# A change to a kernel

A Trainium2 kernel in Tile. Each change is traced through the code before it is run; then its result is given, and at the end why.

## The inputs

From the reference program:

~~~python
D_MODEL = 1024
BATCH = 1
SEQ = 128
DEPTH = 1
DEC_BATCH = 1
DEC_SEQ = 1024
PAST_LEN = 128
GRID_W = 64
D_INNER = 2 * D_MODEL
D_SSD = D_INNER // 2
D_CM = D_INNER - D_SSD
SSD_HEAD_DIM = 64
N_SSD_HEADS = D_SSD // SSD_HEAD_DIM
N_SSD_GROUPS = 4
D_STATE = 128
D_CONV = 5
SSD_CHUNK = 128
CM_CHUNK = 128
N_CM_HEADS = 8
CM_HEAD_DIM = D_CM // N_CM_HEADS
D_FF = 4 * D_MODEL
N_MOD = 6
EPS = 1e-6
D_XBC = D_SSD + 2 * N_SSD_GROUPS * D_STATE
D_IN_PROJ = D_SSD + D_XBC + 2 * N_SSD_HEADS + 2 * D_CM
SPLITS = (D_SSD, D_SSD + D_XBC, D_SSD + D_XBC + 2 * N_SSD_HEADS, D_SSD + D_XBC + 2 * N_SSD_HEADS + D_CM)
kernel_name = "hybrid_ssd_chunkmlp_diffusion_step"
_first_inputs = setup_inputs
_narrow_inputs = setup_inputs
~~~

The reference program's inputs, by name, type and shape:

~~~text
x_prompt: float32 [1, 128, 1024]
x_sample: float32 [1, 1024, 1024]
state_ssd: float32 [1, 1, 2, 16, 64, 128]
c: float32 [1, 1024]
c_ctx: float32 [1024]
w_ada: float32 [1, 1024, 6144]
b_ada: float32 [1, 6144]
norm1_g: float32 [1, 1024]
w_in: float32 [1, 1024, 5152]
conv_w: float32 [1, 5, 2048]
conv_b: float32 [1, 2048]
dt_bias: float32 [1, 2, 16]
A_log: float32 [1, 2, 16]
d_skip: float32 [1, 16]
ssd_norm_g: float32 [1, 1024]
cm_ln_g: float32 [1, 1024]
cm_ln_b: float32 [1, 1024]
cm_w_s: float32 [1, 8, 128, 128]
cm_b_s: float32 [1, 8, 128]
w_out: float32 [1, 2048, 1024]
norm2_g: float32 [1, 1024]
w_ff1: float32 [1, 1024, 4096]
w_ff2: float32 [1, 4096, 1024]
final_norm_g: float32 [1024]
~~~

## The kernel

This version passes the check below. Parts that the changes do not touch are left out, as marked.

~~~python
from contextlib import ExitStack
import concourse.bass as bass
import concourse.tile as tile
from concourse import mybir
from concourse.masks import make_identity
from concourse._compat import with_exitstack
F32 = mybir.dt.float32
F32R = mybir.dt.float32r
AF = mybir.ActivationFunctionType
ALU = mybir.AluOpType
AX = mybir.AxisListType
P = 128
D = 1024
KD = 8
TP = 128
TS = 1024
T = TP + TS
NT = T // P
SL = 384
NS = T // SL
NH = 16
EPS = 1e-6
DFF = 4096
NV = 352
FB = 2
NEG = -1.0e9
_COLS = [("b_ada", 48), ("norm1_g", 8), ("norm2_g", 8), ("ssd_norm_g", 8), ("final_norm_g", 8), ("conv_b", 16),
         ("cm_ln_g", 8), ("cm_ln_b", 8), ("c", 8), ("c_ctx", 8), ("d_skip", 8), ("conv_w", 80)]
NCOL = sum(n for _, n in _COLS)
N_PM = 4
LAG_CONV = 4
Y_WEIGH = 3
Y_ST1 = 1
Y_ST2 = 2
Y_FWD = 1
Y_CHUNK = 2
Y_ADA = 3
AT_ADA = 27
AT_ROW = 8
FIRST = 7
LAG_MIX = 8
LAG_DECAY = 8
AT_N = (9, 14)
M_W2 = 4
AT_C = (1, 4)
AHEAD = 1
LO_DVE = "z"
MATS_AT = (0, 4, 8)
U_AT = (0, 2, 5, 7, 8)
TB = 288
NQ = T // (2 * TB)
NB = DFF // P // 4 - 1
SLOT = ((0, 3), (1, 2))
BANK = {6: 0, 1: 1, 2: 1, 5: 2, 3: 2, 7: 3, 4: 3}
W_OF = {1: 6, 2: 0, 4: 1, 5: 2, 6: 3, 7: 4, 3: 5}
H_OF = {1: 0, 2: 1, 3: 2, 5: 3, 6: 4, 7: 5, 4: 6}
RAW = ((0,1), (1,0), (0, 1))
W0 = (((0, 2),), ((2, 3), (3, 4)), ((4, 6),), ((6, 8),))
KG = ((0, 3), (3, 6), (6, 8))
def cut(c0, c1):
    if c0 < TP < c1:
        return [(c0, TP, 0), (TP, c1, 1)]
    return [(c0, c1, int(c0 >= TP))]
def parts(s):
    return cut(s * SL, (s + 1) * SL)
def scols(s):
    return slice(s * SL, (s + 1) * SL)
def cc(c):
    return slice(c * P + 4, c * P + 4 + P) if c else slice(0, P)
@with_exitstack
def hybrid_layer(ctx, tc, i, y_out, st_out):
    nc = tc.nc
    PS = bass.MemoryType.PSUM
    PE = mybir.EngineType.PE
    cst = ctx.enter_context(tc.tile_pool(name="cst", bufs=1))
    dr = ctx.enter_context(tc.tile_pool(name="dr", bufs=1, space=bass.MemoryType.DRAM))
    held = ExitStack()
    wp = held.enter_context(tc.tile_pool(name="wp", bufs=2, reuse_waits="tile"))
    hp = held.enter_context(tc.tile_pool(name="hp", bufs=6, reuse_waits="tile"))
    pm = held.enter_context(tc.tile_pool(name="pm", bufs=N_PM, space=PS, reuse_waits="tile"))
    pq = held.enter_context(tc.tile_pool(name="pq", bufs=1, space=PS, reuse_waits="tile"))
    stack = ExitStack()
    pools = {}
    def phase(side="left", **sizes):
        nonlocal stack
        stack.close()
        stack = ExitStack()
        for nm in list(pools):
            if nm not in ("x1", "sq", "hid1"):
                del pools[nm]
        for nm, n in sizes.items():
            pools[nm] = stack.enter_context(tc.tile_pool(name=nm, bufs=n, side=side, reuse_waits="tile"))
    def tl(tag, name, shape, dtype=F32):
        return pools[tag].tile([P] + list(shape), dtype, tag=tag, name=name)
    def big(name, shape, dtype=F32):
        return tl("b", name, shape, dtype)
    def med(name, shape=(SL,)):
        return tl("m", name, shape)
    def hpair(name):
        return tuple(hp.tile([P, KD, SL], F32R, tag="h", name=f"{name}{x}") for x in "hl")
    def mps(name="acc", w=SL):
        return pm.tile([P, 512], F32, tag="acc", name=name)[:, :w]
    def bank(tag, name, shape):
        return pq.tile([P] + list(shape), F32, tag=tag, name=name, bufs={"tp": 2, "S": 1, "y": 5 - N_PM}[tag])
    xT_d = dr.tile([NS, P, KD, SL], F32, name="xT_d")
    mix_d = dr.tile([P, KD, T], F32, name="mix_d")
    xc_d = [dr.tile([P, T], F32, name=f"xc_d{k}") for k in range(KD)]
    y_d = [dr.tile([P, 2, T], F32, name=f"y_d{g}") for g in range(4)]
    yz_d = [dr.tile([P, T], F32, name=f"yz_d{k}") for k in range(KD)]
    ycm_d = [dr.tile([P, T], F32, name=f"ycm_d{k}") for k in range(KD)]
    sq_d = dr.tile([P, T], F32, name="sq_d")
    arow_d = dr.tile([NT, 32, P], F32, name="arow_d")
    x1_d = dr.tile([P, KD, T], F32, name="x1_d")
    hid_d = [dr.tile([NQ, 7, P, 2, 2, TB], F32, name=f"hid_d{n}") for n in range(NB)]
    end_d = [[dr.tile([P, 2, 2, TB], F32, name=f"end_d{t}{n}") for n in range(2)] for t in range(2 * NQ)]
    vec = cst.tile([P, NCOL], F32, name="vec")
    nc.sync.dma_start(vec, i["vec"])
    eps_t = cst.tile([P, 1], F32, name="eps_t")
    nc.vector.memset(eps_t, EPS)
    ones = cst.tile([P, P], F32, name="ones")
    nc.vector.memset(ones, 1.0)
    ident = cst.tile([P, P], F32, name="ident")
    make_identity(nc, ident)
    off = {}
    r0 = 0
    for nm, n in _COLS:
        off[nm] = (r0, n)
        r0 += n
    def vcols(nm):
        return vec[:, off[nm][0]:off[nm][0] + off[nm][1]]
    def vcol(nm, k):
        return vec[:, off[nm][0] + k:off[nm][0] + k + 1]
    modT = cst.tile([P, 48, 2], F32, name="modT")
    gain1 = cst.tile([P, KD, 2], F32, name="gain1")
    gain2 = cst.tile([P, KD, 2], F32, name="gain2")
    g_half = cst.tile([P, KD], F32, name="g_half")
    dtr, lcol, wst, atot = (cst.tile([P, NT, 32], F32, name=nm) for nm in ("dtr", "lcol", "wst", "atot"))
    def split(hi, lo, src, lo_eng):
        nc.scalar.copy(hi, src)
        lo_eng.tensor_tensor(out=lo, in0=src, in1=hi.bitcast(F32), op=ALU.subtract)
    def wtile(src, name, tag="w", lo_eng=None):
        if tag == "w":
            raw = wp.tile([P, KD, P], F32, tag="raw", name=name + "r", bufs=2)
            hi, lo = (wp.tile([P, KD, P], F32R, tag="w", name=name + x, bufs=4) for x in "hl")
        else:
            raw = tl(tag + "r", name + "r", (KD, P))
            hi, lo = (tl(tag, name + x, (KD, P), F32R) for x in "hl")
        nc.sync.dma_start(raw, src)
        split(hi, lo, raw, lo_eng or nc.gpsimd)
        return hi, lo
    def product(ps, w, act, beside=None):
        wh, wl = w
        ah, al = act
        n = 0
        for k in range(KD):
            for a, b in ((wh, ah), (wh, al), (wl, ah)):
                nc.tensor.matmul(ps, a[:, k, :], b[:, k, :], start=n == 0, stop=n == 3 * KD - 1)
                n += 1
                if beside and n % KD == 0:
                    beside()
    def rms_factor(reds, name):
        w = reds[0].shape[-1]
        ps = mps(name + "p", w)
        for n, r in enumerate(reds):
            nc.tensor.matmul(ps, ones, r, start=n == 0, stop=n == len(reds) - 1)
        rs = med(name + "s", (w,))
        nc.scalar.activation(rs, ps, AF.Sqrt, bias=eps_t, scale=1.0 / D)
        nc.vector.reciprocal(rs, rs)
        return rs
    def modulate(xk, s, gain, sh0, hs, rs, ks=range(KD)):
        c0 = s * SL
        for a, b, v in parts(s):
            r = slice(a - c0, b - c0)
            for k in ks:
                o = med("hn")[:, :b - a]
                nc.vector.scalar_tensor_tensor(out=o, in0=xk[k][:, r], scalar=gain[:, k, v:v + 1], in1=rs[:, r],
                                               op0=ALU.mult, op1=ALU.mult)
                nc.scalar.activation(hs[0][:, k, r], o, AF.Identity, bias=modT[:, sh0 + k, v:v + 1])
                nc.vector.scalar_tensor_tensor(out=hs[1][:, k, r], in0=o, scalar=modT[:, sh0 + k, v:v + 1],
                                               in1=hs[0][:, k, r].bitcast(F32), op0=ALU.add, op1=ALU.subtract)
    phase("right", b=14, vg=4, m=4, xm=2, wa=2, ws=2, tab=1, cond=1, am=1)
    tab = tl("tab", "tab", (320,))
    nc.sync.dma_start(tab, i["sincos"])
    cw = cst.tile([P, 80], F32, name="cw")
    nc.vector.tensor_scalar(out=cw, in0=vcols("conv_w"), scalar1=0.5, scalar2=None, op0=ALU.mult)
    cbh = cst.tile([P, 16], F32, name="cbh")
    nc.vector.tensor_scalar(out=cbh, in0=vcols("conv_b"), scalar1=0.5, scalar2=None, op0=ALU.mult)
    nc.vector.tensor_scalar(out=g_half, in0=vcols("ssd_norm_g"), scalar1=0.5, scalar2=None, op0=ALU.mult)
    cv = tl("cond", "cond", (KD, 32))
    nc.vector.memset(cv, 0.0)
    for v, nm in ((0, "c_ctx"), (1, "c")):
        th = cst.tile([P, KD], F32, name=f"th{v}")
        nc.scalar.activation(th, vcols(nm), AF.Tanh, scale=0.5)
        nc.vector.scalar_tensor_tensor(out=th, in0=th, scalar=1.0, in1=vcols(nm), op0=ALU.add, op1=ALU.mult)
        nc.vector.tensor_scalar(out=cv[:, :, v], in0=th, scalar1=0.5, scalar2=None, op0=ALU.mult)
    loaded = {}
    def first_ada(q):
        ps = bank("y", "adaps", (256,))
        for n in range(KD // 2):
            wa = big("wa", (2, 2, 256))
            loaded[q] = nc.sync.dma_start(wa, i["w_ada1"][q, n]).ins
            for e in range(2):
                for j in range(2):
                    c = 2 * j + e
                    nc.tensor.matmul(ps[32 * c:32 * c + 32, :], cv[:, 2 * n + e, :], wa[:, e, j, :], start=n == 0,
                                     stop=n == KD // 2 - 1, tile_position=(0, 32 * c), skip_group_check=True)
            if n < KD // 2 - 1:
                yield
        am = tl("am", "am", (256,))
        nc.scalar.copy(am, ps)
        tq = bank("tp", "tq", (2, P))
        for k in range(2):
            nc.tensor.transpose(tq[:, k, :], am[:, k * P:(k + 1) * P], ident)
        tq = tq.rearrange("p k (j e v) -> p e j k v", j=2, e=2)
        ks = slice(2 * q, 2 * q + 2)
        o = modT[:, 0:16, :].rearrange("p (j k) v -> p j k v", j=2)[:, :, ks, :]
        b = vcols("b_ada")[:, 0:16].rearrange("p (j k) -> p j k", j=2)[:, :, ks].unsqueeze(3).to_broadcast([P, 2, 2, 2])
        nc.vector.tensor_tensor(out=o, in0=tq[:, 0, :, :, 0:2], in1=b, op=ALU.add)
        nc.vector.tensor_tensor(out=o, in0=tq[:, 1, :, :, 0:2], in1=o, op=ALU.add)
        nc.vector.scalar_tensor_tensor(out=gain1[:, ks, :], in0=o[:, 1], scalar=1.0,
                                       in1=vcols("norm1_g")[:, ks].unsqueeze(2).to_broadcast([P, 2, 2]), op0=ALU.add, op1=ALU.mult)
        yield
    def ada(r):
        ps = bank("S", "adaps", (512,))
        for k in range(KD):
            for j2 in range(2):
                wa = tl("wa", "wa", (D,)) if j2 else wp.tile([P, D], F32, tag="raw", name="wa", bufs=2)
# ... lines 228 to 234 left out
        am = wp.tile([P, 512], F32, tag="raw", name="am", bufs=2)
# ... lines 236 to 246 left out
    def mkgain(g, sc0, nm):
        for v in range(2):
            nc.vector.scalar_tensor_tensor(out=g[:, :, v], in0=modT[:, sc0:sc0 + 8, v], scalar=1.0,
                                           in1=vcols(nm), op0=ALU.add, op1=ALU.mult)
    def place(x, k, s, eng):
        for a, b, v in parts(s):
            if v == 0:
                continue
            o = x[:, a - s * SL:b - s * SL].rearrange("p (r c) -> p r c", c=64)
            r0, r1 = (a - TP) // 64, (b - TP) // 64
            if k < 4:
                pos = tab[:, k * 16 + r0:k * 16 + r1].unsqueeze(2).to_broadcast([P, r1 - r0, 64])
            else:
                pos = tab[:, 64 * (k - 3):64 * (k - 2)].unsqueeze(1).to_broadcast([P, r1 - r0, 64])
            eng.tensor_tensor(out=o, in0=o, in1=pos, op=ALU.add)
    def square(x, acc):
        sq = med("sq")
        nc.scalar.activation(sq, x, AF.Square)
        if acc is not None:
            nc.vector.tensor_tensor(out=sq, in0=sq, in1=acc, op=ALU.add)
        return sq
    def first_norm(s):
        acc = None
        if s < 2:
            x = hp.tile([P, KD, SL], F32, tag="h", name=f"x{s}")
# ... lines 272 to 293 left out
    def wv_tiles(n):
        for a, b in KG:
            if n == 0 and a < 6:
                wv.append([wp.tile([P, 3, NV], F32R, tag="w", name="wv" + x, bufs=4) for x in "hl"])
            else:
                wv.append([big("wv" + x, (3, NV), F32R) for x in "hl"])
    def load_wv(n, pieces, eng=nc.gpsimd):
        for a, b in pieces:
            wh, wl = wv[3 * n + a // 3]
            r = slice(a % 3, a % 3 + b - a)
            raw = tl("wa", "vraw", (3, NV)) if RAW[n][a % len(RAW[n])] else wp.tile([P, 3, NV], F32, tag="raw", name="vraw", bufs=2)
            raw = raw[:, :b - a, :]
            d = nc.sync.dma_start(raw, i["w_v"][n, :, a:b, :])
            split(wh[:, r, :], wl[:, r, :], raw, eng)
        return d.ins
# ... lines 309 to 313 left out
    def spawn(gen, delay, kind=0):
        work.append([clock[0] + delay, gen, kind])
    def tick():
        clock[0] += 1
        for kind in (0, 1, 2):
            for w in sorted((w for w in work if w[2] == kind), key=lambda w: w[0]):
                if w[0] > clock[0]:
                    break
                d = next(w[1], 0)
                if d == 0:
                    work.remove(w)
                    break
                w[0] = clock[0] + abs(d)
                if d > 0:
                    break
    def wait_for(key):
        while key not in done:
            yield -1
    def v_products(n, k, js, pss, s):
        for j, ps in zip(js, pss):
            tt = slice(j * P, (j + 1) * P)
            a, b = h[s][0][:, k, tt], h[s][1][:, k, tt]
            wh, wl = (x[:, k % 3, :] for x in wv[3 * n + k // 3])
            for e, (x, w) in enumerate(((a, wh), (a, wl), (b, wh))):
                nc.tensor.matmul(ps[:, :NV], x, w, start=k == e == 0, stop=k == KD - 1 and e == 2)
            clock[1] += 3
            if clock[1] >= KD:
                clock[1] -= KD
                tick()
    early_ps = [[mps("vps") for _ in range(3)], [bank("S", "vps", (NV,)), bank("tp", "vps", (NV,)), mps("vps")]]
    row = cst.tile([P, 64 + NH], F32, name="row")
# ... lines 345 to 370 left out
    def row_sums():
        for q in range(2):
            ps = bank("tp", "rps", (4, P))
            nc.tensor.matmul(ps, ones, wsT[:, 4 * q:4 * q + 4, :], start=True, stop=True)
            for j in range(4):
                k = 4 * q + j
                nc.vector.scalar_tensor_tensor(out=bsb[:, k, :], in0=ps[:, j, :], scalar=vcol("cm_ln_b", k),
                                               in1=bsb[:, k, :], op0=ALU.mult, op1=ALU.add)
            yield 3
    def x_stores():
        for s, x in ((0, xk), (1, x1[0])):
            for k in range(KD):
                nc.sync.dma_start(xT_d[s, :, k, :], x[k])
    def next_norm(s, xk, acc):
        rs = rms_factor([acc], "n")
        modulate(xk, s, gain1, 0, h[s], rs)
        yield 1
    def later_ada():
        yield from ada(1)
        yield from ada(2)
        mkgain(gain2, 32, "norm2_g")
    def mix(s, vgs):
        mv = wp.tile([P, 3, 2], F32, tag="mv", name="mv")
        for j in range(3):
            st6 = wp.tile([P, 2, 6], F32, tag="st6", name="st6")
# ... lines 396 to 398 left out
        rstd = wp.tile([P, 3], F32, tag="rstd", name="rstd")
        nc.scalar.activation(rstd, mv[:, :, 1], AF.Sqrt, bias=eps_t)
        nc.vector.reciprocal(rstd, rstd)
        for j in range(3):
            nc.vector.tensor_scalar(out=vgs[j], in0=vgs[j], scalar1=mv[:, j, 0:1], scalar2=rstd[:, j:j + 1],
                                    op0=ALU.subtract, op1=ALU.mult)
        yield LAG_MIX
        for j in range(3):
            t, vg = 3 * s + j, vgs[j]
            mx = vg.rearrange("p (k q) -> p k q", q=P)
            for q in range(2):
                ps = bank("y" if q else "tp", "cps", (4, P))
                for e in range(4):
                    k = 4 * q + e
                    nc.tensor.matmul(ps[:, e, :], vg[:, k * P:(k + 1) * P], wsT[:, k, :], start=True, stop=True)
                for e in range(4):
                    k = 4 * q + e
# ... lines 416 to 419 left out
    def decay_rates():
        A, t0, t1, t2 = (x.rearrange("p c h -> p (c h)") for x in (dtr, wst, atot, lcol))
        nc.vector.tensor_scalar(out=t0, in0=A, scalar1=-1.0, scalar2=None, op0=ALU.mult)
        nc.vector.tensor_tensor(out=t0, in0=t0, in1=A, op=ALU.min)
        nc.scalar.activation(t1, t0, AF.Exp)
        nc.vector.tensor_scalar(out=t0, in0=t1, scalar1=2.0, scalar2=None, op0=ALU.add)
        nc.vector.reciprocal(t0, t0)
# ... lines 427 to 436 left out
        nc.vector.tensor_tensor(out=t2, in0=t2, in1=A, op=ALU.min)
        nc.scalar.activation(row[:, 32:64], row[:, 32:64], AF.Exp)
        nc.vector.scalar_tensor_tensor(out=atot, in0=wst, scalar=-1.0,
                                       in1=row[:, 32:64].unsqueeze(1).to_broadcast([P, NT, 32]), op0=ALU.mult, op1=ALU.mult)
        tri = med("tri", (2, P))
        for d, sg in ((0, 1), (1, -1)):
            nc.gpsimd.affine_select(out=tri[:, d, :], in_=ones, pattern=[[sg, P]], base=0, channel_multiplier=-sg,
                                    compare_op=ALU.is_ge, fill=0.0)
        yield LAG_DECAY
        def dirs(t, d):
            return t.rearrange("p c (g d e) -> p (c g) d e", d=2, e=4)[:, :, d, :]
        for d in range(2):
            ps = bank("tp", "aps", (4 * NT, 4))
            nc.tensor.matmul(ps, tri[:, d, :], dirs(atot, d), start=True, stop=True)
            nc.vector.tensor_copy(dirs(dtr, d), ps)
            yield 1
        ps = bank("y", "tps", (NT, 32))
        nc.tensor.matmul(ps, ones, atot, start=True, stop=True)
        dec = med("dec")[:, :NT * 32].rearrange("p (c h) -> p c h", h=32)
        nc.vector.tensor_tensor(out=dec, in0=ps, in1=dtr, op=ALU.subtract)
        nc.scalar.activation(dec, dec, AF.Exp)
        nc.vector.tensor_tensor(out=wst, in0=dec, in1=wst, op=ALU.mult)
        nc.scalar.activation(atot, ps, AF.Exp)
        nc.vector.tensor_tensor(out=lcol, in0=lcol, in1=dtr, op=ALU.subtract)
        yield 2
        for c0 in range(0, NT, 3):
            ps = bank("tp", "arp", (3, P))
            for c in range(3):
                nc.tensor.transpose(ps[:32, c, :], dtr[:, c0 + c, :], ident)
            arw = med("arw", (3, P))
            nc.vector.tensor_copy(arw[:32], ps[:32])
            nc.sync.dma_start(arow_d[c0:c0 + 3].rearrange("c h t -> h c t"), arw[:32])
            yield 2
    stream = []
# ... lines 471 to 476 left out
    for s in range(NS):
        vgs = [tl("vg", "vg", (D,)) for _ in range(3)]
        if s + 1 < NS:
            if s:
                h.append(hpair(f"h{s + 1}"))
            with tc.issue_after(latest):
                spawn(next_norm(s + 1, *(first_norm(s + 1) if s else x1)), AT_N[s])
        if s == 0:
            with tc.issue_after(latest):
                x_stores()
        for n in range(3):
            early = s == 0 and n < 2
            for js in ((0, 1, 2),) if early else ((0,), (1,), (2,)):
                pss = early_ps[n] if early else [mps("vps")]
                for k in [k for m, k in todo if m == n] if early else range(KD):
                    v_products(n, k, js, pss, s)
                for j, ps in zip(js, pss):
                    t = 3 * s + j
                    if n == 0:
                        nc.vector.tensor_tensor(out=dtr[:, t, :], in0=ps[:, 0:32], in1=row[:, 0:32], op=ALU.add)
                        nc.scalar.activation(vgs[j][:, 0:NV - 32], ps[:, 32:NV], AF.Gelu_apprx_tanh)
                    else:
                        nc.scalar.activation(vgs[j][:, n * NV - 32:(n + 1) * NV - 32], ps[:, 0:NV], AF.Gelu_apprx_tanh)
            if s == NS - 1 and n == 0:
                spawn(decay_rates(), 0)
        spawn(mix(s, vgs), 0)
    wn = wtile(i["w_in"][stream[0][2]], "wi")
    first = []
    for s in range(NS):
        first.append(mps("ips"))
        product(first[s], wn, h[s], tick)
    while work:
        tick()
    phase("right", xtm=1, mask=1, st=6, M=3, xw=1, xs=6, hf=2, yo=2, cb=1, H=2, B=2, cv=4, xp=2, m=2)
    mask = tl("mask", "mask", (2, P))
    nc.gpsimd.memset(mask, 0.0)
    for d, sg in ((0, 1), (1, -1)):
        nc.gpsimd.affine_select(out=mask[:, d, :], in_=mask[:, d, :], pattern=[[sg, P]], base=0, channel_multiplier=-sg,
                                compare_op=ALU.is_ge, fill=NEG)
    class Group:
        xtm = None
        n_x = 0
    def conv(kind, g, m, xp):
        acc = tl("cv", "cv", (1156,))
        nc.scalar.activation(acc, xp[:, 0:1156], AF.Identity, bias=cbh[:, m:m + 1], scale=cw[:, m:m + 1])
        yield 1
        for k in range(1, 5):
            nc.vector.scalar_tensor_tensor(out=acc, in0=xp[:, k:k + 1156], scalar=cw[:, 16 * k + m:16 * k + m + 1],
                                           in1=acc, op0=ALU.mult, op1=ALU.add)
            yield 1
        nc.scalar.activation(xp[:, 0:1156], acc, AF.Tanh)
        nc.vector.scalar_tensor_tensor(out=acc, in0=xp[:, 0:1156], scalar=1.0, in1=acc, op0=ALU.add, op1=ALU.mult)
        G = groups[g]
        if kind == "B":
            G.BT = acc
            spawn(b_tail(G, g), LAG_CONV)
        elif kind == "C":
            G.CT = acc
            spawn(c_tail(G, g), LAG_CONV)
        else:
            nc.sync.dma_start(xc_d[m][:, 0:TP], acc[:, 0:TP])
# ... lines 538 to 541 left out
    def totm(src, put, gap):
        for c0 in range(0, NT, 4):
            n = min(4, NT - c0)
            ps = bank("tp", "tmp", (4, P))
            for c in range(n):
                nc.tensor.transpose(ps[:, c, :], src[:, cc(c0 + c)], ident)
            put(c0, c0 + n, ps[:, :n, :])
            yield gap
    def b_tail(G, g):
        if g:
            yield from wait_for(("states", g - 1))
        G.Bh, G.Bl = (tl("B", "B" + x, (NT, P), F32R) for x in "hl")
        def put(a, b, ps):
            nc.scalar.copy(G.Bh[:, a:b, :], ps)
            nc.vector.tensor_tensor(out=G.Bl[:, a:b, :], in0=ps, in1=G.Bh[:, a:b, :].bitcast(F32), op=ALU.subtract)
        yield from totm(G.BT, put, 1)
    def c_tail(G, g):
        if g:
            yield from wait_for(("scan", g - 1))
        G.cb = tl("cb", "cb", (NT, P))
        for c0 in range(0, NT, 4):
            n = min(4, NT - c0)
            ps = bank("tp", "cbp", (4, P))
            for c in range(n):
                nc.tensor.matmul(ps[:, c, :], G.BT[:, cc(c0 + c)], G.CT[:, cc(c0 + c)], start=True, stop=True)
            nc.scalar.copy(G.cb[:, c0:c0 + n, :], ps[:, :n, :])
            yield 1
    def x_tail(G, g, e, src):
        if g:
            yield from wait_for(("scan", g - 1))
        if G.xtm is None:
            G.xtm = tl("xtm", "xtm", (NT, 256))
        def put(a, b, ps):
            nc.scalar.copy(G.xtm[:, a:b, e * P:(e + 1) * P], ps)
        yield from totm(src, put, 1)
        G.n_x += 1
        if G.n_x == 2:
            done.add(("x", g))
    def heads(t):
        return t.rearrange("p (h q) -> p h q", q=64)
    def scan(g, G):
        def wcol(t, c, d):
            a = 8 * g + 4 * d
            return t[:, c, a:a + 4].unsqueeze(2).to_broadcast([P, 4, 64])
        yield from wait_for(("x", g))
        Ht = [tl("H", "H", (4, 256)) for _ in range(2)]
        Hb = [Ht[c // 4][:, c % 4, :] for c in range(8)]
        Hf = tl("hf", "Hf", (256,))
        nc.sync.dma_start(Hf, i["state"][g, :, 0, :])
        nc.sync.dma_start(Hb[7], i["state"][g, :, 1, :])
        def weigh(c, d):
            xw = tl("xw", "xw", (256,))
            nc.vector.tensor_tensor(out=heads(xw), in0=heads(G.xtm[:, c, :]), in1=wcol(wst, c, d), op=ALU.mult)
            xh, xl = (tl("xs", "xw" + x, (256,), F32R) for x in "hl")
            split(xh, xl, xw, nc.vector)
            return xh, xl
        def state(c, w, ps):
            xh, xl = w
            for n, (a, b) in enumerate(((G.Bh, xh), (G.Bh, xl), (G.Bl, xh))):
                nc.tensor.matmul(ps, a[:, c, :], b, start=n == 0, stop=n == 2)
        def decay(d, c, a, b):
            nc.gpsimd.tensor_tensor(out=heads(b), in0=heads(a), in1=wcol(atot, c, d), op=ALU.mult)
        def mats(c):
            ap = tl("st", "ap", (8, P))
            nc.sync.dma_start(ap, arow_d[c, 8 * g:8 * g + 8, :].partition_broadcast(P))
            ea = None
            if c:
                ea = tl("st", "ea", (8, P))
                nc.scalar.activation(ea, ap, AF.Exp)
                nc.gpsimd.tensor_tensor(out=ea, in0=ea, in1=G.CT[:, cc(c)].unsqueeze(1).to_broadcast([P, 8, P]), op=ALU.mult)
            nc.vector.tensor_tensor(out=ap.rearrange("p (d e) i -> p d e i", d=2), in0=ap.rearrange("p (d e) i -> p d e i", d=2),
                                    in1=mask.unsqueeze(2).to_broadcast([P, 2, 4, P]), op=ALU.add)
            for e in range(8):
                nc.scalar.activation(ap[:, e, :], ap[:, e, :], AF.Exp, bias=lcol[:, c, 8 * g + e:8 * g + e + 1])
            M = tl("M", "M", (4, P))
            nc.vector.tensor_tensor(out=M, in0=ap[:, 0:4], in1=ap[:, 4:8], op=ALU.add)
            nc.gpsimd.tensor_tensor(out=M, in0=M, in1=G.cb[:, c, :].unsqueeze(1).to_broadcast([P, 4, P]), op=ALU.mult)
            return M, ea
        todo = [(0, 0), (0, 1)] + [(c, 1) for c in range(8, 1, -1)]
        todo += [(c, 0) for c in range(1, 8)]
        ws = [weigh(*todo[n]) for n in range(AHEAD)]
        def weighed(n):
            if n + AHEAD < len(todo):
                ws.append(weigh(*todo[n + AHEAD]))
            return ws[n]
        decay(1, 8, Hb[7], Hb[6])
        yield Y_WEIGH
        ps = None
        nxt = []
        for n, (c, d) in enumerate(todo[:9]):
            if n % 2 == 0:
                ps = bank("S", "Sps", (2, 256))
            state(c, weighed(n), ps[:, n % 2, :])
            if n == 1:
                so = tl("st", "so", (2, 256))
                nc.vector.tensor_copy(so, ps)
                nc.sync.dma_start(st_out[g], so)
            elif n > 1:
                nc.vector.tensor_tensor(out=Hb[c - 2], in0=Hb[c - 2], in1=ps[:, n % 2, :], op=ALU.add)
                if c > 2:
                    decay(1, c - 1, Hb[c - 2], Hb[c - 3])
            if n in MATS_AT:
                nxt.append(mats(len(nxt)))
            yield Y_ST1 if n % 2 == 0 else Y_ST2
        yield 2
        Hn = tl("hf", "Hf", (256,))
        decay(0, 1, Hf, Hn)
        for c in range(NT):
            M, ea = nxt.pop(0)
            if 0 < c < 8:
                ps = bank("S", "Sps", (2, 256))
                state(c, weighed(8 + c), ps[:, 0, :])
                nc.vector.tensor_tensor(out=Hn, in0=Hn, in1=ps[:, 0, :], op=ALU.add)
                if c == 7:
                    done.add(("states", g))
                yield Y_FWD
            if c + len(MATS_AT) < NT:
                nxt.append(mats(c + len(MATS_AT)))
            yp = bank("y", "yp", (2, P))
            for e in range(2):
                ops = []
                for j in range(2):
                    hd = 2 * e + j
                    hc = slice(hd * 64, hd * 64 + 64)
                    o = [(G.xtm[:, c, hc], M[:, hd, :])]
                    if c:
                        o += [(Hb[c - 1][:, hc], ea[:, 4 + hd, :]), (Hf[:, hc], ea[:, hd, :])]
                    ops.append(o)
                n = len(ops[0])
                for q in range(n):
                    for j in range(2):
                        a, b = ops[j][q]
                        nc.tensor.matmul(yp[64 * j:64 * j + 64, e, :], a, b, start=q == 0, stop=q == n - 1,
                                         tile_position=(0, 64 * j), skip_group_check=True)
            yt = tl("yo", "yt", (2, P))
            nc.scalar.copy(yt, yp)
            nc.sync.dma_start(y_d[g][:, :, c * P:(c + 1) * P], yt)
            if 0 < c < 8:
                Hf = Hn
                if c < 7:
                    Hn = tl("hf", "Hf", (256,))
                    decay(0, c + 1, Hf, Hn)
            yield Y_CHUNK
        done.add(("scan", g))
    groups = [Group() for _ in range(4)]
    sqa = None
    for n, (kind, g, m) in enumerate(stream):
        w = wn
        if n + 1 < len(stream):
            wn = wtile(i["w_in"][stream[n + 1][2]], "wi", lo_eng=nc.vector if kind in LO_DVE else nc.gpsimd)
        if kind in "BCx":
            xp = tl("xp", "xp", (1160,))
            nc.gpsimd.memset(xp[:, 0:2], 0.0)
            nc.gpsimd.memset(xp[:, 130:134], 0.0)
            nc.gpsimd.memset(xp[:, 1158:1160], 0.0)
        elif kind == "u":
            mxt = tl("xp", "mxt", (T,))
            nc.sync.dma_start(mxt, mix_d[:, g, :])
        else:
            while ("scan", max(g // 2, 2)) not in done:
                tick()
            yt = tl("xp", "yt", (T,))
            nc.sync.dma_start(yt, y_d[g // 2][:, g % 2, :])
            xt = tl("cv", "xt", (T,))
            nc.sync.dma_start(xt, xc_d[g])
            nc.vector.scalar_tensor_tensor(out=yt, in0=xt, scalar=vcol("d_skip", g), in1=yt, op0=ALU.mult, op1=ALU.add)
            if sqa is None:
                sqa = tl("cv", "sqa", (T,))
        for s in range(NS):
            cs = scols(s)
# ... lines 712 to 716 left out
            if kind in "BCx":
                for a, b, v in parts(s):
                    o = a + 2 if v == 0 else a + 6
                    nc.scalar.copy(xp[:, o:o + b - a], ps[:, a - s * SL:b - s * SL])
            elif kind == "u":
                gu = med("gu")
                nc.scalar.activation(gu, ps, AF.Gelu_apprx_tanh)
                nc.vector.tensor_tensor(out=mxt[:, cs], in0=mxt[:, cs], in1=gu, op=ALU.mult)
            else:
                th = med("th")
                nc.scalar.activation(th, ps, AF.Tanh, scale=0.5)
                nc.vector.scalar_tensor_tensor(out=th, in0=th, scalar=1.0, in1=ps, op0=ALU.add, op1=ALU.mult)
                nc.vector.tensor_tensor(out=yt[:, cs], in0=yt[:, cs], in1=th, op=ALU.mult)
                sq = sqa[:, cs] if g == 0 else med("sq4")
                nc.scalar.activation(sq, yt[:, cs], AF.Square)
                if g:
                    nc.gpsimd.tensor_tensor(out=sqa[:, cs], in0=sqa[:, cs], in1=sq, op=ALU.add)
        if kind in "BCx":
            spawn(conv(kind, g, m, xp), 0, 2)
        elif kind == "u":
            nc.sync.dma_start(ycm_d[g], mxt)
        else:
            nc.sync.dma_start(yz_d[g], yt)
    nc.sync.dma_start(sq_d, sqa)
    region.close()
    stack.close()
    pools.clear()
    pools["sq"] = held.enter_context(tc.tile_pool(name="sq", bufs=2, reuse_waits="tile"))
    pools["x1"] = ctx.enter_context(tc.tile_pool(name="x1", bufs=KD, side="right", reuse_waits="tile"))
    phase("right", a0=2, m=5, rsy=1, w2=4, w2r=2)
    x1 = [tl("x1", "x1", (T,)) for k in range(KD)]
    for k in range(KD):
        nc.sync.dma_start(x1[k].rearrange("p (s t) -> p s t", t=SL), xT_d[:, :, k, :].rearrange("s p t -> p s t"))
    def add_scaled(ps, m, cols, g0):
        for a, b, v in cut(cols.start, cols.stop):
            nc.vector.scalar_tensor_tensor(out=x1[m][:, a:b], in0=ps[:, a - cols.start:b - cols.start],
                                           scalar=modT[:, g0 + m, v:v + 1], in1=x1[m][:, a:b], op0=ALU.mult, op1=ALU.add)
    def out_product(half, m, slices, acts, w):
        for s in slices:
            ps = mps("ops")
            product(ps, w, acts[s])
            add_scaled(ps, m, scols(s), 16)
            if half == 0:
                sumsq(s, xs1[s][m])
    def cm_acts(s, pair):
        ah, al = pair
        for k in range(KD):
            ld = med("ld")
            nc.sync.dma_start(ld, ycm_d[k][:, scols(s)])
            split(ah[:, k, :], al[:, k, :], ld, nc.vector)
        return pair
    def ssd_acts(s, pair):
        ah, al = pair
        for k in range(KD):
            ld = med("ld")
            nc.sync.dma_start(ld, yz_d[k][:, scols(s)])
            nc.gpsimd.tensor_tensor(out=ld, in0=ld, in1=rs_y[:, scols(s)], op=ALU.mult)
            nc.scalar.activation(ah[:, k, :], ld, AF.Copy, scale=g_half[:, k:k + 1])
            nc.vector.scalar_tensor_tensor(out=al[:, k, :], in0=ld, scalar=g_half[:, k:k + 1], in1=ah[:, k, :].bitcast(F32),
                                           op0=ALU.mult, op1=ALU.subtract)
        return pair
    def a0pair(name):
        return tuple(tl("a0", name + x, (KD, SL), F32R) for x in "hl")
    acts = [cm_acts(0, a0pair("c0"))]
    rs_y = tl("rsy", "rs_y", (T,))
    for s0, slices in enumerate(((0,), (1, 2))):
        for m in range(KD):
            out_product(1, m, slices, acts, wtile(i["w_out"][1, m], "wo", "w2" if m % 2 and (s0 or m > M_W2) else "w", nc.vector if m % 2 else nc.gpsimd))
            if s0 == 0 and m in AT_C:
                acts.append(cm_acts(len(acts), hpair(f"c{len(acts)}")))
                if len(acts) == NS:
                    nc.sync.dma_start(rs_y, sq_d)
            if 0 in slices and m >= KD - NS:
                s = m - KD + NS
                r = rs_y[:, scols(s)]
                ps = mps("rps")
                nc.tensor.matmul(ps, ones, r, start=True, stop=True)
                nc.scalar.activation(r, ps, AF.Sqrt, bias=eps_t, scale=0.25 / D)
                nc.vector.reciprocal(r, r)
    xs1 = [[x1[k][:, scols(s)] for k in range(KD)] for s in range(NS)]
    sums = {}
    def sumsq(key, x, eng=nc.vector):
        if key not in sums:
            sums[key] = tl("sq", "red", (x.shape[-1],))
            nc.scalar.activation(sums[key], x, AF.Square)
        else:
            sq = med("sq", (x.shape[-1],))
            nc.scalar.activation(sq, x, AF.Square)
            eng.tensor_tensor(out=sums[key], in0=sums[key], in1=sq, op=ALU.add)
    h2 = []
    def norm2(s):
        rs = rms_factor([sums[s]], "n")
        h2.append(hpair(f"h2{s}"))
        modulate(xs1[s], s, gain2, 24, h2[s], rs)
        for k in range(KD):
            nc.sync.dma_start(x1_d[:, k, scols(s)], x1[k][:, scols(s)])
# ... lines 813 to 818 left out
    phase(rh=2, m=6)
    first = ExitStack()
    pools["r"] = first.enter_context(tc.tile_pool(name="r", bufs=4, side="right", reuse_waits="tile"))
    def ff1(f, put, w=None, slices=range(NS)):
        w = w or wtile(i["w_ff1"][f], "w1")
        for s in slices:
            ps = mps("fps")
            product(ps, w, h2[s])
            put(s, ps)
    def to_blocks(e, R):
        def put(s, ps):
            for t in range(2 * NQ):
                a, b = max(t * TB, s * SL), min((t + 1) * TB, (s + 1) * SL)
                if a < b:
                    nc.scalar.activation(R[t // 2][:, SLOT[e][t % 2], a - t * TB:b - t * TB], ps[:, a - s * SL:b - s * SL], AF.Relu)
        return put
    def combine(R, n, q):
        b11, b21, b22, t1, t2, t3, t4 = (R[:, j, :] for j in range(7))
        nc.scalar.activation(R[:, 0:4, :], R[:, 0:4, :], AF.Square)
        for o, x, y, op in ((t3, b22, t1, ALU.subtract), (t1, t1, b11, ALU.subtract), (t2, t3, b11, ALU.add), (t4, b21, t2, ALU.subtract)):
            nc.gpsimd.tensor_tensor(out=o, in0=x, in1=y, op=op)
        rh = tl("rh", "rh", (7, TB), F32R)
        split(rh, R.bitcast(F32R), R, nc.vector)
        for z, x in enumerate((rh.bitcast(F32), R)):
            nc.sync.dma_start(hid_d[n // 2][q, :, :, n % 2, z, :].rearrange("j p t -> p j t"), x)
    ring = iter(["x1"] * 8 + ["hid1"] * 7 + ["hid2"] * 3 + (["x1"] * 8 + ["hid1"] * 7 + ["hid2"] * 3) * 8)
    def ringed(name, shape, dtype=F32R):
        return tl(next(ring), name, shape, dtype)
    def w2_load(kb, m, place):
        for e in range(2):
            for f, o in ((0, 6), (1, 0)):
                nc.sync.dma_start(place[e][:, o:o + 2, :], i["w_ff2"][4 * kb + 2 * e + f][:, 2 * m:2 * m + 2, :])
    def w2_combine(F):
        a12, a22, s1, s2, s3, s4, a11, a21 = (F[..., j, :] for j in range(8))
        for o, x, y, op in ((s3, a11, a21, ALU.subtract), (s1, a21, a22, ALU.add), (s2, s1, a11, ALU.subtract), (s4, a12, s2, ALU.subtract)):
            nc.gpsimd.tensor_tensor(out=o, in0=x, in1=y, op=op)
    def hidden(kb, q, js):
        out = {}
        for j in js:
            out[j] = ringed("hid", (2, 2, TB))
            nc.sync.dma_start(out[j].bitcast(F32), hid_d[kb][q, H_OF[j]])
        return out
    SOLE, MORE = (1, 7, 5, 6), (2, 4, 3)
    ORDER = [(js, q) for js in (SOLE, MORE) for q in range(NQ)]
    def first_operands():
        F = [ringed("wf", (8, P), F32) for e in range(2)]
        w2_load(0, 0, F)
        yield
        for js, q in ORDER[:2] + [(MORE[:1], 0)]:
            for j in js:
                h_first[q].update(hidden(0, q, (j,)))
                yield
        for e in range(2):
            w2_combine(F[e])
            w_first[0][e], w_first[1][e] = (ringed("w2" + x, (7, P)) for x in "hl")
            split(w_first[0][e], w_first[1][e], F[e][:, 0:7, :], nc.vector)
# ... lines 875 to 877 left out
    for n in range(2 * NB):
        R = [tl("r", "r", (7, TB)) for _ in range(NQ)]
# ... lines 880 to 894 left out
    pools["hid1"] = ctx.enter_context(tc.tile_pool(name="hid1", bufs=7, side="right", reuse_waits="tile"))
    for n in range(4):
        def put(s, ps):
            fa, fh = med("fa"), tl("m", "fh", (SL,), F32R)
            nc.scalar.activation(fa, ps, AF.Relu)
            nc.scalar.activation(fa, fa, AF.Square)
            split(fh, fa.bitcast(F32R), fa, nc.vector)
            for z, x in enumerate((fh.bitcast(F32), fa)):
                for t in range(2 * NQ):
                    a, b = max(t * TB, s * SL), min((t + 1) * TB, (s + 1) * SL)
                    if a < b:
                        nc.sync.dma_start(end_d[t][n // 2][:, n % 2, z, a - t * TB:b - t * TB], x[:, a - s * SL:b - s * SL])
# ... lines 907 to 916 left out
    pf = banks.enter_context(tc.tile_pool(name="pf", bufs=2, space=PS, reuse_waits="tile"))
    phase(wf1=1, wr1=2, x=1, fin=6, hid2=3, wf0=1, wr0=2, acc=8)
    acc = [[tl("acc", "acc", (7, TB)) for _ in range(NQ)] for _ in range(4)]
    def w2_blocks(kb, m):
        F = tl(f"wf{m % 2}", "wf", (2, 8, P))
        w2_load(kb, m, (F[:, 0], F[:, 1]))
        w2_combine(F)
        wh, wl = (tl(f"wr{m % 2}", "w2" + x, (2, 7, P), F32R) for x in "hl")
        for e in range(2):
            split(wh[:, e], wl[:, e], F[:, e, 0:7, :], nc.vector)
        return [[wh[:, 0], wh[:, 1]], [wl[:, 0], wl[:, 1]]]
    def products(ps, js, w, h, first):
        for j in js:
            n = 0
            for e in range(2):
                for wz, hz in ((0, 0), (0, 1), (1, 0)):
                    nc.tensor.matmul(ps[:, BANK[j], :TB], w[wz][e][:, W_OF[j], :], h[j][:, e, hz, :], start=first and n == 0, stop=n == 5,
                                     skip_group_check=True)
                    n += 1
    def evict(o, ps, fresh):
        if fresh:
            return nc.scalar.copy(o, ps).ins
        return nc.vector.tensor_tensor(out=o, in0=o, in1=ps, op=ALU.add).ins
    def slot(m, t):
        return acc[m // 2][t // 2][:, ((4, 5), (6, 3))[m % 2][t % 2], :]
    def assemble(m, q):
        A = acc[m][q]
# ... lines 944 to 947 left out
        nc.sync.dma_start(x[:, 0, :], x1_d[:, 2 * m + 1, c + TB:c + 2 * TB])
        nc.gpsimd.tensor_tensor(out=A[:, 0], in0=A[:, 0], in1=A[:, 1], op=ALU.add)
        nc.gpsimd.tensor_tensor(out=A[:, 3], in0=A[:, 3], in1=A[:, 2], op=ALU.add)
        behind = yield
        with tc.issue_after(behind):
            nc.vector.tensor_tensor(out=A[:, 5:7], in0=A[:, 5:7], in1=A[:, 0:1].to_broadcast([P, 2, TB]), op=ALU.add)
            nc.vector.tensor_tensor(out=A[:, 3], in0=A[:, 3], in1=A[:, 0], op=ALU.add)
        for e in range(2):
            for t in range(2):
                o, t0 = slot(2 * m + e, 2 * q + t), (2 * q + t) * TB
                for a, b, v in cut(t0, t0 + TB):
                    r = slice(a - t0, b - t0)
                    nc.scalar.activation(o[:, r], o[:, r], AF.Copy, scale=modT[:, 40 + 2 * m + e, v:v + 1])
        nc.gpsimd.tensor_tensor(out=A[:, 3:7], in0=A[:, 3:7], in1=x, op=ALU.add)
        yield
    todo = []
    def put_together(behind):
        if todo:
            todo.pop(0).send(behind)
    units = [(kb, m) for kb in range(NB) for m in range(4)]
    w_next = w_first
    for n, (kb, m) in enumerate(units):
        w = w_next
        if n + 1 < len(units):
            w_next = w2_blocks(*units[n + 1])
        if m == 0:
# ... lines 974 to 976 left out
        pss = [pf.tile([P, 4, 512], F32, tag="u", name="ups") for _ in range(NQ)]
        for js, q in ORDER:
            products(pss[q], js, w, hs[q], js is SOLE)
            last = evict(*((acc[m][q][:, 0:4, :], pss[q][:, 0:4, :TB]) if js is SOLE else (acc[m][q][:, 4:7, :], pss[q][:, 1:4, :TB])), kb == 0)
            if kb == NB - 1 and (js, q) == ORDER[2]:
                g = assemble(m, 0)
                next(g)
                todo.append(g)
        if kb == NB - 1 and m:
            put_together(last)
    banks.close()
    pl = ctx.enter_context(tc.tile_pool(name="pl", bufs=6, space=PS, reuse_waits="tile"))
    pn = ctx.enter_context(tc.tile_pool(name="pn", bufs=2, space=PS, reuse_waits="tile"))
    ws, fs = [], [[None, None] for t in range(2 * NQ)]
    def f_load(t, n):
        fs[t][n] = ringed("f", (2, 2, TB))
        nc.sync.dma_start(fs[t][n].bitcast(F32), end_d[t][n])
    for n in range(4):
        raw = tl(f"wf{n % 2}", "wl", (KD, P))
        nc.sync.dma_start(raw, i["w_ff2"][4 * NB + n])
        ws.append([ringed("w" + x, (KD, P)) for x in "hl"])
        split(*ws[n], raw, nc.vector)
        if n % 2:
            f_load(0, n // 2)
# ... lines 1001 to 1004 left out
    def final(t, c0, c1, reds):
        cols = slice(c0, c1)
        ps = pn.tile([P, 512], F32, tag="n", name="nps")[:, :c1 - c0]
        for n, r in enumerate(reds):
            nc.tensor.matmul(ps, ones, r[:, cols], start=n == 0, stop=n == len(reds) - 1)
        rs = tl("fin", "rs", (c1 - c0,))
        nc.scalar.activation(rs, ps, AF.Sqrt, bias=eps_t, scale=1.0 / D)
        nc.vector.reciprocal(rs, rs)
        for m in range(KD):
            x = slot(m, t)[:, cols]
            if m not in early:
                nc.vector.scalar_tensor_tensor(out=x, in0=x, scalar=vcol("final_norm_g", m), in1=rs, op0=ALU.mult, op1=ALU.mult)
            else:
                nc.gpsimd.tensor_tensor(out=x, in0=x, in1=rs, op=ALU.mult)
            (nc.scalar if t == 2 * NQ - 1 and m % 2 else nc.sync).dma_start(y_out[m, :, t * TB + c0:t * TB + c1], x)
    behind = None
    for t in range(2 * NQ):
        red = tl("fin", "red", (TB,))
        for m in range(KD):
            ps = pl.tile([P, 512], F32, tag="l", name="lps")[:, :TB]
            k = 0
            for n, (wh, wl) in enumerate(ws):
                for a, z in ((wh, 0), (wh, 1), (wl, 0)):
                    nc.tensor.matmul(ps, a[:, m, :], fs[t][n // 2][:, n % 2, z, :], start=k == 0, stop=k == 11)
                    k += 1
            o = slot(m, t)
            for a, b, v in cut(t * TB, (t + 1) * TB):
                r = slice(a - t * TB, b - t * TB)
                last = nc.vector.scalar_tensor_tensor(out=o[:, r], in0=ps[:, r], scalar=modT[:, 40 + m, v:v + 1], in1=o[:, r],
                                                      op0=ALU.mult, op1=ALU.add).ins
            sq = red if m == 0 else tl("fin", "sq", (TB,))
            nc.scalar.activation(sq, o, AF.Square)
            if 0 < m < KD - 1 or (m and t < 2 * NQ - 1):
                nc.gpsimd.tensor_tensor(out=red, in0=red, in1=sq, op=ALU.add)
            if m in early:
                nc.scalar.activation(o, o, AF.Copy, scale=vcol("final_norm_g", m))
            if t == 0 and m == 0:
                put_together(last)
            if t < 2 and m in (1, 5):
                g = assemble(2 * t + m // 4, 1)
                next(g)
                todo.append(g)
            if t < 2 and m in (3, 7):
                put_together(last)
            if m == 2 and t:
                final(t - 1, 0, TB, [behind])
        behind = red
    for c in range(0, TB, TB // 2):
        final(2 * NQ - 1, c, c + TB // 2, [red, sq])
    stack.close()
def _positions():
    import numpy as np
    nf = D // 4
    omega = (np.float32(1.0) / (np.float32(10000.0) ** (np.arange(nf, dtype=np.float32) / np.float32(nf)))).astype(np.float32)
    ar = np.arange(16, dtype=np.float32)[:, None] * omega
    ac = np.arange(64, dtype=np.float32)[:, None] * omega
    a = np.concatenate([np.sin(ar), np.cos(ar)], 1).astype(np.float32).T.reshape(4, P, 16)
    b = np.concatenate([np.sin(ac), np.cos(ac)], 1).astype(np.float32).T.reshape(4, P, 64)
    return np.concatenate([a.transpose(1, 0, 2).reshape(P, 64), b.transpose(1, 0, 2).reshape(P, 256)], 1)
def _layout(x):
    import numpy as np
    def fcol(a):
        return a.reshape(-1, P).T
    def wcols(w, cols):
        w = w[:, cols].reshape(KD, P, -1, P)
        return w.transpose(2, 1, 0, 3)
    def gde(a):
        return a.reshape(a.shape[:-1] + (2, 4, 4)).swapaxes(-3, -2).reshape(a.shape)
    w = {k: v[0] for k, v in x.items() if k not in ("c_ctx", "final_norm_g")}
    tok = np.concatenate([x["x_prompt"][0], x["x_sample"][0]], 0)
    vecs = {nm: fcol(x[nm] if nm in ("c_ctx", "final_norm_g") else w[nm].reshape(-1)) for nm, _ in _COLS if nm != "d_skip"}
    vecs["d_skip"] = fcol(np.repeat(w["d_skip"], 64))
# ... lines 1077 to 1079 left out
    return {
# ... lines 1081 to 1089 left out
        "w_in": wcols(win, order),
        "w_out": np.stack([wcols(w["w_out"][:D], slice(None)), wcols(w["w_out"][D:], slice(None))]),
        "w_ff1": wcols(w["w_ff1"], slice(None)),
        "w_ff2": w["w_ff2"].reshape(DFF // P, P, KD, P),
        "sincos": _positions(),
    }
_OUTS = [("y", (KD, P, T)), ("state", (4, P, 512))]
def kernel(**inputs):
# ... lines 1098 to 1104 left out
    for name, a in _layout({k: _np.asarray(v) for k, v in inputs.items()}).items():
        a = _np.ascontiguousarray(a)
        arrays[f"in_{name}_dram"] = a
        args[name] = nc.dram_tensor(f"in_{name}_dram", a.shape, _mybir.dt.from_np(a.dtype), kind="ExternalInput").ap()
    outs = [nc.dram_tensor(f"out_{nm}_dram", shape, F32, kind="ExternalOutput").ap() for nm, shape in _OUTS]
# ... lines 1110 to 1112 left out
    y = r["out_y_dram"].reshape(D, T).T
    st = r["out_state_dram"].reshape(4, P, 2, 4, 64).transpose(2, 0, 3, 4, 1)
    return (_np.ascontiguousarray(y[:TP])[None], _np.ascontiguousarray(y[TP:])[None],
            _np.ascontiguousarray(st).reshape(1, 1, 2, NH, 64, P))
~~~

## The check

Each version is built for the chip and then run in the instruction-level simulator with its race detector on. The run must end, and the outputs must be finite and agree with the reference within bounds. A version can fail by a data race, a semaphore race, a deadlock, NaN or inf, wrong values, a read of memory that it has not written, or a refusal by the build. The simulator fills memory that was never written with NaN and refuses most reads of bytes that still belong to an earlier tile. Tile gives a tile its slot at its first write; tiles of one tag take their slots in the order in which the code first writes them, while other ready work may be reordered; a deadlock over slots is found when the kernel is built.

## Change 1, to the kernel above

~~~diff
--- before.py
+++ after.py
@@ -101,7 +101,7 @@
     def mps(name="acc", w=SL):
         return pm.tile([P, 512], F32, tag="acc", name=name)[:, :w]
     def bank(tag, name, shape):
-        return pq.tile([P] + list(shape), F32, tag=tag, name=name, bufs={"tp": 2, "S": 1, "y": 5 - N_PM}[tag])
+        return pq.tile([P] + list(shape), F32, tag=tag, name=name, bufs={"tp": 1, "S": 1, "y": 2}[tag])
     xT_d = dr.tile([NS, P, KD, SL], F32, name="xT_d")
     mix_d = dr.tile([P, KD, T], F32, name="mix_d")
     xc_d = [dr.tile([P, T], F32, name=f"xc_d{k}") for k in range(KD)]
@@ -507,7 +507,7 @@
         product(first[s], wn, h[s], tick)
     while work:
         tick()
-    phase("right", xtm=1, mask=1, st=6, M=3, xw=1, xs=6, hf=2, yo=2, cb=1, H=2, B=2, cv=4, xp=2, m=2)
+    phase("right", xtm=1, mask=1, st=4, M=3, ea=4, xs=6, hf=2, yo=2, cb=1, H=2, B=2, cv=4, xp=2, m=2)
     mask = tl("mask", "mask", (2, P))
     nc.gpsimd.memset(mask, 0.0)
     for d, sg in ((0, 1), (1, -1)):
@@ -590,10 +590,12 @@
         nc.sync.dma_start(Hf, i["state"][g, :, 0, :])
         nc.sync.dma_start(Hb[7], i["state"][g, :, 1, :])
         def weigh(c, d):
-            xw = tl("xw", "xw", (256,))
-            nc.vector.tensor_tensor(out=heads(xw), in0=heads(G.xtm[:, c, :]), in1=wcol(wst, c, d), op=ALU.mult)
             xh, xl = (tl("xs", "xw" + x, (256,), F32R) for x in "hl")
-            split(xh, xl, xw, nc.vector)
+            for e in range(4):
+                q, x = slice(64 * e, 64 * e + 64), 8 * g + 4 * d + e
+                nc.scalar.activation(xh[:, q], G.xtm[:, c, q], AF.Copy, scale=wst[:, c, x:x + 1])
+                nc.vector.scalar_tensor_tensor(out=xl[:, q], in0=G.xtm[:, c, q], scalar=wst[:, c, x:x + 1], in1=xh[:, q].bitcast(F32),
+                                               op0=ALU.mult, op1=ALU.subtract)
             return xh, xl
         def state(c, w, ps):
             xh, xl = w
@@ -606,9 +608,10 @@
             nc.sync.dma_start(ap, arow_d[c, 8 * g:8 * g + 8, :].partition_broadcast(P))
             ea = None
             if c:
-                ea = tl("st", "ea", (8, P))
-                nc.scalar.activation(ea, ap, AF.Exp)
-                nc.gpsimd.tensor_tensor(out=ea, in0=ea, in1=G.CT[:, cc(c)].unsqueeze(1).to_broadcast([P, 8, P]), op=ALU.mult)
+                ea = tl("ea", "ea", (4, P))
+                for j in range(2):
+                    nc.sync.dma_start(ea[64 * j:64 * j + 64], arow_d[c, 8 * g + j:8 * g + 8:2, :].partition_broadcast(64))
+                nc.scalar.activation(ea, ea, AF.Exp)
             nc.vector.tensor_tensor(out=ap.rearrange("p (d e) i -> p d e i", d=2), in0=ap.rearrange("p (d e) i -> p d e i", d=2),
                                     in1=mask.unsqueeze(2).to_broadcast([P, 2, 4, P]), op=ALU.add)
             for e in range(8):
@@ -659,22 +662,21 @@
                 nxt.append(mats(c + len(MATS_AT)))
             yp = bank("y", "yp", (2, P))
             for e in range(2):
-                ops = []
                 for j in range(2):
                     hd = 2 * e + j
-                    hc = slice(hd * 64, hd * 64 + 64)
-                    o = [(G.xtm[:, c, hc], M[:, hd, :])]
-                    if c:
-                        o += [(Hb[c - 1][:, hc], ea[:, 4 + hd, :]), (Hf[:, hc], ea[:, hd, :])]
-                    ops.append(o)
-                n = len(ops[0])
-                for q in range(n):
-                    for j in range(2):
-                        a, b = ops[j][q]
-                        nc.tensor.matmul(yp[64 * j:64 * j + 64, e, :], a, b, start=q == 0, stop=q == n - 1,
-                                         tile_position=(0, 64 * j), skip_group_check=True)
+                    nc.tensor.matmul(yp[64 * j:64 * j + 64, e, :], G.xtm[:, c, hd * 64:hd * 64 + 64], M[:, hd, :], start=True, stop=True,
+                                     tile_position=(0, 64 * j), skip_group_check=True)
             yt = tl("yo", "yt", (2, P))
             nc.scalar.copy(yt, yp)
+            if c:
+                yq = bank("y", "yq", (2, 2, P))
+                for d, H in ((1, Hb[c - 1]), (0, Hf)):
+                    for e in range(2):
+                        nc.tensor.matmul(yq[:, d, e, :], H[:, e * P:(e + 1) * P], G.CT[:, cc(c)], start=True, stop=True)
+                ed = ea.rearrange("p (d e) i -> p d e i", d=2)
+                nc.vector.tensor_tensor(out=ed, in0=yq, in1=ed, op=ALU.mult)
+                for d in (1, 0):
+                    nc.gpsimd.tensor_tensor(out=yt, in0=yt, in1=ed[:, d], op=ALU.add)
             nc.sync.dma_start(y_d[g][:, :, c * P:(c + 1) * P], yt)
             if 0 < c < 8:
                 Hf = Hn
@@ -1046,7 +1048,7 @@
                 todo.append(g)
             if t < 2 and m in (3, 7):
                 put_together(last)
-            if m == 2 and t:
+            if m == 4 and t:
                 final(t - 1, 0, TB, [behind])
         behind = red
     for c in range(0, TB, TB // 2):
~~~

### Trace

1. The hunks in order.
 (a) `bank`: tag `tp` goes from 2 to 1 PSUM buffer, `y` from 1 to 2, `S` stays 1.
 (b) `phase`: `st` 6 to 4, `xw` dropped, new pool `ea=4`.
 (c) `weigh`: the `xw` staging tile is gone; four 64-column ScalarE/VectorE pairs write `xh`, `xl` from `G.xtm` and `wst`.
 (d) `mats`: `ea` becomes `[P,4,P]`, loaded by two half-partition DMAs from `arow_d`; the `G.CT` multiply is gone.
 (e) chunk loop: only M products go to `yp`; a new `yq` bank takes H by CT, is scaled by `ed` on VectorE, and is added to `yt` on GpSimd.
 (f) `final(t - 1, ...)` moves from m == 2 to m == 4.

2. PSUM space. `pm` holds `N_PM` = 4 banks. `pq` held 2+1+1 = 4 and now holds 1+1+2 = 4. The total is 8 banks, exactly the eight of 2 KiB that the Trainium skill gives per partition. `yq` is 2*2*128*4 = 2048 bytes, one bank.

3. SBUF space. An `st` slot is 8*128*4 = 4096 bytes: 24576 falls to 16384. `xw` frees 1024. `ea` adds 4*2048 = 8192. The net is 1024 bytes less, so the phase still fits.

4. Is one `tp` slot enough in the first phase? `early_ps` asks for `bank("tp", "vps", (NV,))`, and `first_ada` asks for `bank("tp", "tq", (2, P))`. If an n=1 product were written before the last `tq`, that `tq` would wait for `vps`, which waits for its k=7 product, which needs `gain1` from `tq`. The printed loop runs the remaining products from `todo`; which pairs ran earlier, between `first_ada` calls, lies in lines 345 to 370, left out. `W0` names four load groups by k, but its use is left out too. No printed line puts an n=1 product ahead of a `tq`, so this stays a risk and is not established.

5. Later `tp` users in that phase include `row_sums`, `mix` at q=0, `decay_rates`. Suppose `tick` emits `row_sums` inside the n=1 products. Its `rps` queues behind `vps`; `vps` is released by the printed `Gelu_apprx_tanh` reads, which need only `h[0]` and `wv`. Nothing there takes data from `rps`, so no cycle forms through data alone. `mix` takes `tp` then `y`, each read out by its own consumer.

6. `tp` in the scan phase: `b_tail`, `c_tail`, `x_tail`. Each tile is filled and read out by `put` or `nc.scalar.copy(G.cb...)`. A read-out may wait for a `B`, `cb` or `xtm` slot held by the scan of g-1. That scan uses `S` and `y` only, never `tp`, and `wait_for` has its releasing instructions written first. The wait resolves.

7. `weigh`. For c, d: x = 8g+4d+e and q = 64e..64e+63. The old `wcol` used columns 8g+4d to +3, broadcast over 64, so the scales match. `xh` is the product rounded to F32R; `xl` is the product minus `xh`, as before. `scale=wst[:, c, x:x + 1]` is a `[P,1]` pointer operand, which ScalarE takes; the VectorE scalar is fp32 `[P,1]` too. Four e values cover all 256 columns before `state` reads. `xs=6` gives three pairs; with `AHEAD = 1` two are live.

8. `ea` loading. For j=1, g=0 the slice is 1:8:2, rows 1,3,5,7; for j=0 rows 0,2,4,6. Row 8g+4d+2e+j lands at index 2d+e on partitions 64j to 64j+63. The two DMAs fill all 128 partitions before `AF.Exp` reads the whole tile. `arow_d` was written in `decay_rates` for every chunk group c0 = 0,3,6, so all bytes exist.

9. `ea` slots. Chunk 0 makes none. MATS_AT yields chunks 1 and 2; c=0 adds 3; c=1 adds 4 before chunk 1 is consumed: live 1,2,3,4, exactly four. At c=2 chunk 5 takes the slot of chunk 1, whose last reader was the GpSimd add at c=1. At c=5 chunk 8 takes chunk 4's slot, and no more follow. `x_tail` of g+1 waits for `("scan", g)`, so scans do not overlap.

10. `M` and `st`. M is still 3 with a fourth requested before M_c is used. M_{c+3} is a VectorE add waiting for the M_c matmuls; those read `G.xtm` and M_c only and write `yp`, so they do not wait behind it. `st` now carries only `ap` and `so`; both release after their own phase, and four slots suffice.

11. The arithmetic of `yq`. The old term was, for head hd, the sum over n of H[n,q] * ea[i] * CT[n,i]. Since ea[i] does not depend on n, it can be applied after the product. `H[:, e*P:(e+1)*P]` puts head 2e+j on output partitions 64j to 64j+63, which is the half that holds row 2e+j. d=1 pairs with `Hb[c - 1]` and old rows 4+hd; d=0 with `Hf` and rows hd. Both agree. At c=8 `Hf` is the state assigned at c=7 and `Hb[7]` is the loaded one.

12. Bank rules for `yp`, `yq`. Each matmul has start and stop true and its own region. The skill says a starting matmul clears the written bits of its bank and quadrants but keeps data; no later matmul accumulates there, so the four quarters of `yq` survive. All operands are F32, K = 128. The multiply has one PSUM input on VectorE and writes SBUF; GpSimd sees only `yt` and `ed`, both SBUF, as it must.

13. `y` slots. yp(c) is read by `nc.scalar.copy`, yq(c) by the VectorE multiply. Two slots alternate, and neither read waits for a later `y` tile. `yt` is copied, added to twice, then stored; `yo=2` frees after the DMA, with Tile ordering the four accesses.

14. `G.CT` is now read until c=8 instead of by `mats(8)` at c=5. The `cv` slot is held longer. A conv tile of the next group or `xt` may wait for it, but scan g takes no `cv` tile and needs nothing from the next group. As far as data goes, its matmuls can run and release CT. With `sqa` held and CT of group 3 held, two of four slots remain for `xt` and the tails.

15. `final` at m == 4. `behind` is red of t-1, live with the current `red`; `fin=6` leaves four for sq and rs. Each sq is freed by its own add or, at the end, by the last `final`. `final(0)` at t=1 touches q=0 slots; `assemble(..., 1)` at t=1 touches q=1. `final(1)` at t=2 comes after every `put_together`. Only timing moves.

16. Weighing. The printed lines show no certain fault. The riskiest new access in the scan is the read of `ea` by `tensor_tensor(out=ed, in0=yq, in1=ed)`; the two `ea[64 * j:64 * j + 64]` DMAs fill it in the matching head order. The remaining danger is the single `tp` slot against `first_ada`, a build deadlock if unseen lines open the n=1 sum early. A pass is forecast, with deadlock as the second choice.

Verdict before the run: it passes the check (chance of passing: 64 in 100).

### Result

The version deadlocked.

~~~text
DeadlockException: Deadlock detected!
Tile tq_432 (needed by I-433, InstMatmult from kernel.py::213) is waiting for a slot of tag 'tp' of pool 'pq' (bufs=1); all of that tag's slots are held by vps_231.
Tile wvh_603 (needed by I-613, InstTensorCopy from kernel.py::139) is waiting for a slot of tag 'b' of pool 'b' (bufs=14); all of that tag's slots are held by wa_472, wa_487, wa_502, wa_517, wvh_271, wvh_277, wvh_279, wvh_281, wvh_601, wvl_272, wvl_278, wvl_280, wvl_282, wvl_602.
Tile xm_859 (needed by I-860, InstDMACopy from kernel.py::281) is waiting for a slot of tag 'xm' (without tag= or offset=, a tile's tag is its name) of pool 'xm' (bufs=2); all of that tag's slots are held by xm_846, xm_852.
Tile wa_1109 (needed by I-1110, InstDMACopy from kernel.py::229) is waiting for a slot of tag 'raw' of pool 'wp' (bufs=2); all of that tag's slots are held by vraw_615, wa_1046.
Tile wa_1113 (needed by I-1114, InstDMACopy from kernel.py::229) is waiting for a slot of tag 'wa' (without tag= or offset=, a tile's tag is its name) of pool 'wa' (bufs=2); all of that tag's slots are held by vraw_611, wa_1050.
If the tiles on a line above must be live at the same time, raise bufs= for their tag or give some of them another tag.
  line 1112, in kernel: with _tile.TileContext(nc) as tc:
~~~

## Trying a fix

Step 4 names this fault: `vps_231`, the n=1 sum from `early_ps`, holds the only `tp` slot that `tq_432` needs. Hunk (a) set it off. The sum needs another bank, and `y`, grown to 2, supplies it while leaving one `y` slot for `adaps`.

~~~diff
--- before.py
+++ after.py
@@ -341,5 +341,5 @@
                 clock[1] -= KD
                 tick()
-    early_ps = [[mps("vps") for _ in range(3)], [bank("S", "vps", (NV,)), bank("tp", "vps", (NV,)), mps("vps")]]
+    early_ps = [[mps("vps") for _ in range(3)], [bank("S", "vps", (NV,)), bank("y", "vps", (NV,)), mps("vps")]]
     row = cst.tile([P, 64 + NH], F32, name="row")
     todo = [(n, k) for q in range(0, KD, 2) for n in range(2) for k in (q, q + 1)]
~~~

While the early sum is open, `tp` has one slot for `tq` and `y` has one left for `adaps`, the same free counts as in the passing kernel. PSUM stays at eight banks. The new risk is the order of first writes within `y`, but an earlier `adaps` is read out by its `am` copy. A second fault in the scan phase, hidden by this deadlock, could still appear, chiefly from the longer hold on `G.CT`. Chance of passing: 84 in 100.

The patched version passed the check.

The run confirms that moving the n=1 sum from `tp` to `y` removes the deadlock, and that nothing behind it failed this check; the patched version was not run on a chip. The patch cures the fault for the check and gives up no part of the change: the scan still has two `y` slots. Opening that sum after the last `tq` would break this cycle too, but it was not run, and the lines that start the early products are left out.

## Why change 1 failed

The rule is Tile's: a slot frees only after the last access to its tile, and for a sum that is the read after its last product. A sum that is opened ahead of a tile of its own tag through which one of its operands is made therefore needs a second slot of that tag. `"tp": 2` supplied it before the change: the sum kept one bank and the transposes cycled through the other.

On a chip. The build stops while the instructions are being ordered, so no program exists and nothing reaches a chip.

The trace in hindsight. Step 4 described the exact cycle, then left it with "No printed line puts an n=1 product ahead of a `tq`", and step 16 ranked it below a pass. A pass needed the n=1 sum in `tp` to start after the last transpose, which step 4 had not shown.

Printed lines pointed the other way. `early_ps` names six banks at once for n=0 and n=1, four from `pm` and one each from `S` and `tp`, which suggests that the two sets are meant to be open together. The later loop runs `[k for m, k in todo if m == n]` for both n, so the (n, k) pairs look like a list of leftovers; had no n=1 pair run earlier, `range(KD)` would serve for n=1. The `todo` line, printed only as context of the patch, agrees: it lists n=1 with k=0 and 1 before n=0 with k=2 and 3. The lines that take pairs from it between the `first_ada` calls stay left out; the message shows that `vps_231` was opened before `tq_432`.

Steps 2 and 3 recount correctly (8 banks; 1024 bytes less). Step 5 took up most of the users that come after, where no cycle forms. The run of the patched version shows that one `tp` slot serves them, but it does not test `rps` queued behind `vps`, since the patch moves that `vps` to `y`.

To carry over. When a change lowers the buffers of a tag, list every tile of that tag in every phase, and check whether one that is held open, such as a long accumulation, needs something produced through a later tile of the same tag before it can be released.
